# A change to a kernel

A Trainium2 kernel in raw Bass. Each change is traced through the code before it is run; then its result is given, and at the end why.

## The inputs

From the reference program:

~~~python
D_MODEL = 1024
BATCH = 1
SEQ = 256
DEPTH = 2
HEAD_DIM = 64
A_HEADS = 8
A_KV_HEADS = 2
A_GROUP = A_HEADS // A_KV_HEADS
A_WINDOW = 128
A_BLOCK = 128
A_BAND_BLOCKS = 3
B_HEADS = 8
GRID_W = 64
B_MAX_ROWS = 8
B_WIN_C = 16
B_QBLOCK_C = 16
B_KBAND_C = 32
FFN_HIDDEN = -(-8 * D_MODEL // (3 * 256)) * 256
ROPE_THETA = 10000.0
EPS = 1e-6
NEG = -1e30
A_Q_W = A_HEADS * HEAD_DIM
A_KV_W = A_KV_HEADS * HEAD_DIM
B_W = B_HEADS * HEAD_DIM
IN_WIDTHS = [A_Q_W, A_KV_W, A_KV_W, B_W, B_W, B_W, D_MODEL, D_MODEL]
IN_COLS = sum(IN_WIDTHS)
IN_SPLITS = np.cumsum(IN_WIDTHS)[:-1].tolist()
N_HEADS_A = 8
HEAD_DIM_A = 64
D_A = N_HEADS_A * HEAD_DIM_A
ATTN_PATTERNS = ((128, 1), (512, 4), (2048, 16))
ATTN_BLOCK = 128
NUM_BUCKETS = 32
MAX_DISTANCE = 2048
N_HEADS_M = 4
HEAD_DIM_M = 128
D_M = N_HEADS_M * HEAD_DIM_M
CONV_K = 4
MLSTM_CHUNK = 128
P_IN = 3 * D_A + 2 * D_M
D_FF = 2816
N_EXPERTS = 8
TOP_K = 2
D_FF_E = 3584
N_DENSE = (DEPTH + 1) // 2
N_MOE = DEPTH // 2
def setup_inputs(seed=0):
    out = dict(first_inputs(seed))
    for name, value in second_inputs(seed + 1).items():
        if name != "x":
            out[name + "_2"] = value
    return out
def setup_inputs(seed=0):
    import zlib
    import numpy as np
    out = dict(_drawn_inputs(seed))
    spreads = {}
    factors = {'attn_norm_g': 7.415,
     'q_norm_a': 8.0,
     'k_norm_a': 8.0,
     'sink_a': 8.0,
     'q_norm_b': 8.0,
     'k_norm_b': 8.0,
     'rel_bias_b': 2.836,
     'rel_bias_2': 3.507,
     'b_gate_2': 8.0,
     'conv_b_2': 8.0,
     'm_norm_g_2': 25.453,
     'router_b_2': 8.0}
    for name, (base, spread) in spreads.items():
        noise = np.random.default_rng([zlib.crc32(name.encode()), seed]).standard_normal(out[name].shape)
        drawn = base * np.exp(spread * noise) if base else spread * noise
        out[name] = __import__('jax').numpy.asarray(drawn.astype(out[name].dtype))
    for name, factor in factors.items():
        out[name] = (out[name] * factor).astype(out[name].dtype)
    return out
~~~

## The kernel

This version passes the check below. Parts that the changes do not touch are left out, as marked.

~~~python
import concourse.bass as bass
from concourse import mybir
from contextlib import ExitStack
import math
import numpy as np
NEG = -1e30
EPS = 1e-6
LN_EPS = 1e-5
ALPHA = 4.0 ** 0.25
NRAW = 3
NSET = 3
SLOT = 2048
# ... lines 13 to 117 left out
    def mark(self, *key):
        self.n += self.step
        self.value[key] = self.n
        return self.sem, self.step
    def at(self, *key):
        return self.sem, self.value[key] if self.counted else self.value.get(key, 0)
# ... lines 124 to 128 left out
        self.number, self.at, self.uses, self.emptied = {}, 0, [0] * 8, []
    def again(self):
        self.at, self.uses = 0, [0] * 8
# ... lines 132 to 159 left out
    def wait_ge(self, sem, value):
        return self
# ... lines 162 to 164 left out
    def wait_ge(self, sem, value):
        if self.passed.get(id(sem), 0) < value:
            self.passed[id(sem)] = value
            self.q.wait_ge(sem, value)
# ... lines 169 to 187 left out
        self.source, at = [], 0
# ... lines 189 to 201 left out
        self.place, self.before, self.turn = [], [], []
# ... lines 203 to 220 left out
def program(nc, x_d, pos_d, ws_d, vec_d, row_d, ln_d, rel_d, relb_d, rw_d, cst_d, one_d, lnc_d, out_d):
# ... lines 222 to 232 left out
    with ctx:
# ... lines 234 to 261 left out
        def at(name, offset, n, dt=f32):
            assert offset + n <= 22016
            return nc.alloc_sbuf_tensor_at(name, [128, n], dt, offset=arena_at + 4 * offset)
        U = at("U", 0, 7168)
# ... lines 266 to 310 left out
        sm = shelf(0, both + [("F", 2)])
        sm.update(shelf(48, [(n + a + str(t), c) for t in range(2) for a, h in (("a", 10), ("b", 16))
                             for n, c in (("hss", h), ("hms", h), ("hrs", h))]
                        + [(n + a + str(t), 8) for t in range(2) for a in "ab" for n in ("mx", "nm", "su", "es", "rz")]))
        sm.update(shelf(48, [(n + "c" + str(t), 8) for t in range(2) for n in ("mx", "nm", "su", "rz")]
                        + [(n, 8) for n in ("FL", "ab", "lg", "FN")]
                        + [(n + "m" + str(t), 4) for t in range(2) for n in ("mx", "nm", "gd", "nq", "rq", "ve", "rv")]
                        + [(n + "m" + str(t), c) for t in range(2) for n, c in (("st", 24), ("ag", 8))]
                        + [(n + str(t), 8) for t in range(2) for n in ("lo", "rk", "d")]
                        + [(n + str(t), 1) for t in range(2) for n in ("v1", "a1")]
                        + [("se", 16), ("most", 1), ("total", 1), ("off", 1), ("spread", 1)]))
        XV = X[:, :].rearrange("p (t n) -> p t n", t=2)
        HV = tuple(h[:, :].rearrange("p (k n) -> p k n", k=8) for h in (HH, HL))
        MV = tuple(h[:, :].rearrange("p (k n) -> p k n", k=8) for h in (MH, ML))
        FV = [v[:, :].rearrange("p (f n) -> p f n", f=22) for v in (FH, FL_)]
        EV = [v[:, :].rearrange("p (f n) -> p f n", f=28) for v in (EH, EL)]
        GV = [[v[:, 1024 * i:1024 * i + 1024].rearrange("p (k n) -> p k n", k=8) for v in (GH, GL)] for i in range(2)]
        bias_at = arena_at + 4 * 22016
        TURNED = (at("TURNED0", 20480, 1024)[:, :], BIAS[:, 2048:3072])
        NORMED = (at("NORMED0", 12288, 1024)[:, :], BIAS[:, 2048:3072])
        OA = [[v[:, :].rearrange("p (k n) -> p k n", k=4) for v in pair] for pair in (
            (at("OAH0", 4608, 1024, f32r), at("OAL0", 5632, 1024, f32r)),
            (nc.alloc_sbuf_tensor_at("OAH1", [128, 1024], f32r, offset=bias_at + 4 * 2048),
             at("OAL1", 20992, 1024, f32r)))]
        OB = [[v[:, :].rearrange("p (k n) -> p k n", k=4)
               for v in (at("OBH", 11264, 1024, f32r), at("OBL", 12288, 1024, f32r))],
              [v[:, 4:8, :] for v in HV]]
        QAT = [U[:, 768 * t:768 * t + 768] for t in range(2)]
        QBT = [U[:, 1536 + 1536 * t:3072 + 1536 * t] for t in range(2)]
        REL = at("REL", 4608, 48 * 64)
        QB0 = U[:, 6656:7168]
        def turned_rows(a, t):
            return {"a": (QT[:, 0:2048], PT[:, :]), "c": LB}[a][t]
        def turned_piece(a, c):
            return QBT[c // 2][:, 512 * (c % 2):512 * (c % 2) + 512] if a == "b" else PT[:, 512 * c:512 * c + 512]
        def backwards(v):
            return v.rearrange("p (a n) -> p a n", n=128)[:, :, ::-1]
        RULE, STEPS = U[:, 0:1024], U[:, 1024:2048]
        KD = LB[0]
        ROOM = (LB[1][:, 0:1280], LB[0][:, 512:1792])
        O2 = QT[:, 0:1024]
        XM, XC, ZT, QM, KM, VM, VT = [U[:, 1024 * i:1024 * i + 1024] for i in range(7)]
        RWV = RWS[:, :].rearrange("p (k i n) -> p k i n", k=8, i=2)
        IFT = PT[:, 1024:1280]
        BV = [VECS[:, VEC["qk_b"] + i:VEC["qk_b"] + i + 1] for i in range(4)]
        def vec(name, i):
            return VECS[:, VEC[name] + i:VEC[name] + i + 1]
        def weights(s, k, a, n):
            return tuple(w[:, 0:k * a * n].rearrange("p (k a n) -> p k a n", k=k, a=a)
                         for w in sets[stream.number[s] % NSET])
        signals = []
        def signal(name, step=1):
            signals.append(Signal(ctx.enter_context(nc.semaphore("s_" + name)), step))
            return signals[-1]
        landed = {n: ctx.enter_context(nc.semaphore("s_" + n)) for n in raws}
        x_in, cst_in, small_in = [signal(f"x{t}_in", 16) for t in range(2)], signal("cst_in", 16), signal("small_in", 16)
        ident_in, zeroed = signal("ident_in", 16), signal("zeroed")
        first_half, second_half = signal("first_half", 16), signal("second_half", 16)
        g_first, g_in, ln_in, bias_in = signal("g_first", 16), signal("g_in", 16), signal("ln_in", 16), signal("bias_in", 16)
        rel_in, masked = signal("rel_in", 16), signal("masked")
        scr_out, final_out, heavy_out = signal("scr_out", 16), signal("final_out", 16), signal("heavy_out", 16)
        totalled, centred, squared, spread = (signal(n) for n in ("totalled", "centred", "squared", "spread"))
        hi, lo, used = signal("hi"), signal("lo"), signal("used")
        pool_lo, last_quarter = signal("pool_lo"), signal("last_quarter")
        part = signal("part")
        square, mean, root, normed = signal("square"), signal("mean"), signal("root"), signal("normed")
        power = signal("power")
        scaled = signal("scaled")
        angle, trig, turns, gain = signal("angle"), signal("trig"), signal("turns"), signal("gain")
        hsquare, hsum, hmean, hroot, hnormed = (signal(n) for n in ("hsquare", "hsum", "hmean", "hroot", "hnormed"))
        cosine, sine, roped = signal("cosine"), signal("sine"), signal("roped")
        table = signal("table")
        top, raised, sinks_in, sink_exp, evened = (signal(n) for n in ("top", "raised", "sinks_in", "sink_exp", "evened"))
        merged, mixed = signal("merged"), signal("mixed")
        conved, tanhed, xc = signal("conved"), signal("tanhed"), signal("xc")
        zed, forget, forget_exp, decay, inputs, forgets = (
            signal(n) for n in ("zed", "forget", "forget_exp", "decay", "inputs", "forgets"))
        ruled = signal("ruled")
        guard_in, guard, weighed, quotient, ostat, oroot, onorm, turned = (
            signal(n) for n in ("guard_in", "guard", "weighed", "quotient", "ostat", "oroot", "onorm", "turned"))
        step, last_step = signal("step"), signal("last_step")
        router_split, gap, gap_exp, gate_done, chosen, tokens_in = (
            signal(n) for n in ("router_split", "gap", "gap_exp", "gate_done", "chosen", "tokens_in"))
        picked, choice_weight, added = signal("picked"), signal("choice_weight"), signal("added")
        addressed, sent_out, filled = signal("addressed"), signal("sent_out", 16), signal("filled", 16)
        rows_in = [signal(f"rows{i}_in", 16) for i in range(2)]
        part_out = [signal(f"part{i}_out", 16) for i in range(2)]
        choice_in = [signal(f"choice{i}_in", 16) for i in range(4)]
        blocked, blocks_out, hidden_done = signal("blocked"), signal("blocks_out", 16), signal("hidden_done")
        blocks_in = [signal(f"blocks{i}_in", 16) for i in range(2)]
        p_blocked = signal("p_blocked")
        p_out, p_in = ([signal(f"p_{n}{t}", 16) for t in range(2)] for n in ("out", "in"))
        flag, select, selr, yhi, ydone = (signal(n) for n in ("flag", "select", "selr", "yhi", "ydone"))
        groups = Groups(banks, *([ctx.enter_context(nc.semaphore(f"s_{n}{i}")) for i in range(8)]
                                 for n in ("full", "out")))
        full, out = groups.full, groups.out
        freed = {}
        until = [0]
        T, A, V, G, S = (Engine(q) for q in (nc.tensor, nc.scalar, nc.vector, nc.gpsimd, nc.sync))
        def t_mm(o, l, r, start, stop):
            return T.q.matmul(o, l, r, start=start, stop=stop)
        def t_mm3(o, l, r, start, stop):
            T.q.matmul(o, l[0], r[0], start=start, stop=False)
            T.q.matmul(o, l[0], r[1], start=False, stop=False)
            return T.q.matmul(o, l[1], r[0], start=False, stop=stop)
        def lo_of(s):
            return pool_lo if s in SECOND.values() else lo
        def t_weights(s, k):
            if s in SECOND.values() and k == 3:
                T.wait_ge(*last_quarter.at(s))
            else:
                T.wait_ge(*lo_of(s).at(s, k // stream.half[s]))
        def t_free(s, by):
            freed[stream.number[s]] = by
        def t_turn_x(b, t, unread=None):
            src = LB[0][:, 1024 * t:1024 * t + 1024] if b < 4 else XV[:, t, :]
            T.wait_ge(*ident_in.at())
            for c4 in range(2):
                room = groups.take(T, "h", b, t, c4)
                if unread and c4 == 0:
                    unread(room)
                if b == 4:
                    T.wait_ge(*out("dn", 1, t, c4))
                else:
                    T.wait_ge(*normed.at(b, t, c4))
                for c in range(4):
                    a = 512 * c4 + 128 * c
                    ins = T.q.transpose(room[:, 128 * c:128 * c + 128], src[:, a:a + 128], ident)
                ins.then_inc(*groups.fill("h", b, t, c4))
        def t_rows(room, s, t, lhs, ready, n, k0, step_k):
            w = weights(s, step_k, 1, n)
            for k in range(step_k):
                t_weights(s, k)
                T.wait_ge(*ready(k0 + k, t))
                ins = t_mm3(room[:, 0:n], [v[:, k0 + k, 128 * t:128 * t + 128] for v in lhs],
                            [v[:, k, 0, :] for v in w], k0 + k == 0, k0 + k == 7)
            return ins
# ... lines 448 to 676 left out
                        if turned:
                            weights_t = backwards(weights_t)
                        ins = t_mm(room[64 * p:64 * p + 64, 128 * c:128 * c + 128], v(2 * c + p, i), weights_t,
                                   i == 0, i == kts - 1)
            ins.then_inc(*groups.fill("to", l, a, t))
        def t_block_outputs(l, a, t, kts, v, ready, turned=False):
            room = groups.take(T, "to", l, a, t)
            P = turned_rows(a, t)[:, 0:1024 * kts].rearrange("p (b x q) -> p x b q", b=4, q=32)
            T.wait_ge(*p_in[t].at(l, a, 3))
            for c in range(4):
                for i in range(kts):
                    T.wait_ge(*ready(i))
                    for p in range(2):
                        weights_t = P[:, (2 * c + p) * kts + i]
                        if turned:
                            weights_t = weights_t[:, ::-1, ::-1]
                        ins = t_mm(room[64 * p:64 * p + 64, 128 * c:128 * c + 128].rearrange("p (b q) -> p b q", b=4),
                                   v(2 * c + p, i), weights_t, i == 0, i == kts - 1)
            ins.then_inc(*groups.fill("to", l, a, t))
        def t_turn_m(l, t):
            room = groups.take(T, "to", l, "m", t)
            T.wait_ge(*onorm.at(l, t))
            for c in range(4):
                ins = T.q.transpose(room[:, 128 * c:128 * c + 128], O2[:, 512 * t + 128 * c:512 * t + 128 * c + 128],
                                    ident)
            ins.then_inc(*groups.fill("to", l, "m", t))
        def t_fold(l, name, n, src, ready):
            for c2 in range(n // 256):
                room = groups.take(T, "fold", l, name, c2)
                for c in (2 * c2, 2 * c2 + 1):
                    for t in range(2):
                        for mark in ready(t):
                            T.wait_ge(*mark)
                        a = 256 * (c % 2) + 128 * t
                        ins = T.q.transpose(room[:, a:a + 128], src(t)[:, 128 * c:128 * c + 128], ident)
                ins.then_inc(*groups.fill("fold", l, name, c2))
        def t_normed(l):
            return lambda k, t: out("h", 2 * l, t, k // 4)
        def t_block_one(l):
            s = BASE[l]
            def kva(t):
                room = groups.take(T, "kva", l, t)
                t_row_groups(room, s + KVA, t, 2 * l, 256, 0, 8, t == 0).then_inc(*groups.fill("kva", l, t))
            t_first_products(s + QA, 2 * l, 512, [("qa", l, t) for t in range(2)], lambda: t_turn_x(2 * l, 1), kva)
            t_free(s + KVA, full("kva", l, 1))
            if l == 0:
                room = groups.take(T, "table")
                T.wait_ge(*small_in.at())
                t_mm(room[0:8, 0:384], PT[0:32, 384:392], PT[0:32, 0:384], True, True).then_inc(*groups.fill("table"))
            t_tokens(s + QB, HV, t_normed(l), 512, [("qb", l, t) for t in range(2)])
            t_tokens(s + KB, HV, t_normed(l), 512, [("kb", l, t) for t in range(2)])
            t_tokens(s + VB, HV, t_normed(l), 512, [("vb", l, t) for t in range(2)])
            t_fold(l, "qa", 512, lambda t: QAT[t][:, 0:512], lambda t: [roped.at(l, t, 0)])
            t_fold(l, "ka", 256, lambda t: KD[:, 256 * t:256 * t + 256], lambda t: [roped.at(l, t, 2)])
            def q_a(h, t):
                a = 256 * (h // 2) + 128 * t
                return QT[64 * (h % 2):64 * (h % 2) + 64, a:a + 128]
            def k_a(h):
                a = 1024 + 256 * (h // 4)
                return QT[64 * (h % 2):64 * (h % 2) + 64, a:a + 256]
            def ready_a(h):
                return [out("fold", l, "qa", h // 4), out("fold", l, "ka", 0)]
            t_gate(l, 0)
            t_scores(l, "a", 0, q_a, k_a, 256, ready_a)
            t_gate(l, 1)
            t_scores(l, "a", 1, q_a, k_a, 256, ready_a)
            t_gate(l, 2)
            t_fold(l, "qb", 512, lambda t: QBT[t][:, 0:512], lambda t: [hnormed.at(l, "b", t)])
            t_fold(l, "kb", 512, lambda t: QBT[t][:, 512:1024], lambda t: [hnormed.at(l, "b", t)])
            def q_b(h, t):
                a = 256 * (h // 2 % 2) + 128 * t
                return (QB0 if h < 4 else QT[:, 2048:2560])[64 * (h % 2):64 * (h % 2) + 64, a:a + 128]
            def k_b(h):
                a = 2560 + 256 * (h // 2)
                return QT[64 * (h % 2):64 * (h % 2) + 64, a:a + 256]
            def ready_b(h):
                return [out("fold", l, "qb", h // 4), out("fold", l, "kb", h // 4)]
            def v_a(h, i):
                return QAT[i][:, 640 + 64 * (h // 4):704 + 64 * (h // 4)]
            def v_b(h, i):
                return QBT[i][:, 1024 + 64 * h:1088 + 64 * h]
            def even(l, a, t, h):
                return evened.at(l, a, t, h // 4)
            t_gate(l, 3)
            t_scores(l, "b", 0, q_b, k_b, 256, ready_b)
            t_gate(l, 4)
            t_scores(l, "b", 1, q_b, k_b, 256, ready_b)
            t_gate(l, 5)
            t_block_outputs(l, "a", 0, 2, v_a, lambda i: out("kva", l, i))
            t_turn_p(l, "b", 0, 8, 2, even)
            t_gate(l, 6, (0,))
            t_outputs(l, "b", 0, 2, v_b, lambda i: out("vb", l, i), True)
            t_turn_p(l, "b", 1, 8, 2, even)
            t_gate(l, 6, (1,))
            t_block_outputs(l, "a", 1, 2, v_a, lambda i: out("kva", l, i))
            t_outputs(l, "b", 1, 2, v_b, lambda i: out("vb", l, i), True)
            t_gate(l, 7)
            t_mix(l)
            t_down(s + OUT, MV, lambda k, t: mixed.at(l, k), 8, "wo", l, 2, tail=lambda: t_turn_x(2 * l + 1, 0))
            t_feed_forward(l, s + HID, s + DOWN)
        def t_feed_forward(l, s_hidden, s_down):
            t_swiglu(s_hidden, HV, lambda k, t: out("h", 2 * l + 1, t, k // 4), F_CHUNKS, 2, l,
                     first=lambda: t_turn_x(2 * l + 1, 1))
            t_down(s_down, FV, lambda k, t: hidden_done.at(l, k // 4), 22, "dn", l, 2,
                   tail=lambda: t_turn_x(2 * l + 2, 0))
        def t_block_two(l):
            s = BASE[l]
            def pair(c):
                return [[(0, c_, HV, lambda k: [out("h", 2 * l, t, k // 4) for t in range(2)]) for c_ in range(2)]]
            t_first_products(s + V2, 2 * l, 512, [("v", l, t) for t in range(2)], lambda: t_turn_x(2 * l, 1),
                             lambda t: None)
            for c in range(2):
                t_features(s + Q2 + c, 8, 1, 256, pair(c), [("q", l, c)])
            for c in range(2):
                t_features(s + K2 + c, 8, 1, 256, pair(c), [("k", l, c)])
            def q_c(h, t):
                a = 256 * (h // 2) + 128 * t
                return QT[64 * (h % 2):64 * (h % 2) + 64, a:a + 128]
            def k_c(h):
                a = 1024 + 256 * (h // 2)
                return QT[64 * (h % 2):64 * (h % 2) + 64, a:a + 256]
            def v_c(h, i):
                return QT[:, 2048 + 512 * i + 64 * h:2112 + 512 * i + 64 * h]
            def ready_c(h):
                return [out("q", l, h // 4), out("k", l, h // 4)]
            t_scores(l, "c", 0, q_c, k_c, 128, ready_c)
            for c in range(2):
                t_features(s + XM2 + c, 8, 1, 256, pair(c), [("xm", l, c)])
            for c in range(2):
                t_features(s + Z2 + c, 8, 1, 256, pair(c), [("z", l, c)])
            t_scores(l, "c", 1, q_c, k_c, 256, ready_c)
            t_gate(l, 0)
            t_gate(l, 1)
            t_gate(l, 2, (0,))
            t_block_outputs(l, "c", 0, 1, v_c, lambda i: out("v", l, i), True)
            t_gate(l, 2, (1,))
# ... lines 813 to 857 left out
            for h2 in range(2):
# ... lines 859 to 861 left out
                for h in (2 * h2, 2 * h2 + 1):
                    o = 256 * (h % 2) + 128
                    ins = t_mm(room[:, o:o + 128], FNV[:, 0, h:h + 1].to_broadcast([128, 128]), ones, False, h % 2 == 1)
# ... lines 865 to 890 left out
        def t_router():
            def sixteen(k):
                return RWS[:, None, 16 * k:16 * k + 16].to_broadcast([128, 16, 16])
# ... lines 894 to 1058 left out
        def a_head_square(l, a, t):
            heads = 10 if a == "a" else 16
            src = QAT[t][:, 0:640] if a == "a" else QBT[t][:, 0:1024]
            for key in (("qa", l, t), ("kva", l, t)) if a == "a" else (("qb", l, t), ("kb", l, t)):
# ... lines 1063 to 1193 left out
        def a_block_one(l):
# ... lines 1195 to 1210 left out
            a_copy(QBT[0][:, 0:512], ("qb", l, 0), 512)
# ... lines 1212 to 1215 left out
            a_copy(QBT[0][:, 512:1024], ("kb", l, 0), 512)
            a_hi(s + VB + 2)
            a_hi(s + VB + 3)
            a_copy(QBT[0][:, 1024:1536], ("vb", l, 0), 512)
# ... lines 1220 to 1233 left out
            a_copy(QB0, ("fold", l, "qb", 0), 512, BV[2 * l], True)
            a_copy(QT[:, 2560:3072], ("fold", l, "kb", 0), 512, BV[2 * l + 1])
# ... lines 1236 to 1701 left out
        def v_head_norm(l, a, t):
            heads = 10 if a == "a" else 16
            vv = (QAT[t][:, 0:640] if a == "a" else QBT[t][:, 0:1024]).rearrange("p (h d) -> p h d", h=heads)
            V.wait_ge(*hroot.at(l, a, t))
            V.q.tensor_tensor(vv, vv, sm[f"hrs{a}{t}"][:, :, None].to_broadcast([128, heads, 64]),
                              ALU.mult).then_inc(*hnormed.mark(l, a, t))
        def v_cosines(l, t):
            if t == 1:
                V.wait_ge(*out("h", 2 * l, 1, 1))
            V.wait_ge(*hnormed.at(l, "a", t))
            V.wait_ge(*turns.at(l, t, 1, 1))
            for w, (h0, h1) in enumerate(((0, 8), (8, 10))):
                n = h1 - h0
                cg = CS[:, 256 * t + 128 * w:256 * t + 128 * w + 64]
                V.q.tensor_tensor(ROOM[t][:, 64 * h0:64 * h1].rearrange("p (h d) -> p h d", h=n),
                                  QAT[t][:, 64 * h0:64 * h1].rearrange("p (h d) -> p h d", h=n),
                                  cg[:, None, :].to_broadcast([128, n, 64]), ALU.mult).then_inc(*cosine.mark(l, t, w))
# ... lines 1719 to 1748 left out
        def v_even(l, a, t, n):
            su, rz = (sm[f"{x}{a}{t}"] for x in ("su", "rz"))
            for r in range(2):
# ... lines 1752 to 1760 left out
                V.q.tensor_tensor(P, P, rz[:, own][:, :, None].to_broadcast([128, 4, n]),
                                  ALU.mult).then_inc(*evened.mark(l, a, t, r))
        def v_even_blocks(l, a, t, n):
            su, kts = sm[f"su{a}{t}"], n // 128
            turned = PT[:, 0:8 * n].rearrange("p (b r x k) -> p r x b k", b=4, r=2, k=32)
            for r in range(2):
# ... lines 1767 to 1776 left out
                V.q.reciprocal(rz.rearrange("p (h i) -> p h i", h=4),
                               su[:, own][:, :, None].to_broadcast([128, 4, kts])).then_inc(*step.mark())
                V.wait_ge(*step.now())
                V.q.tensor_tensor(turned[:, r], P,
                                  rz[:, :, None, None].to_broadcast([128, 4 * kts, 4, 32]),
# ... lines 1782 to 1795 left out
                V.q.tensor_tensor(ML[:, 256 * f:256 * f + 256], GT[:, 512 * f:512 * f + 256],
                                  MH[:, 256 * f:256 * f + 256].bitcast(f32), ALU.subtract).then_inc(*mixed.mark(l, f))
            for j in range(4):
                v_lo(s + j + 2)
                for c in range(2):
                    f = 2 * j + c
                    g = GT[:, 512 * f:512 * f + 512]
                    V.wait_ge(*out("gate", l, f))
                    V.wait_ge(*full("mix", l, j, c))
                    V.q.scalar_tensor_tensor(g, g, 1.0, groups.bank("mix", l, j, c)[:, :], ALU.add,
                                             ALU.mult).then_inc(*groups.empty("mix", l, j, c))
                    V.wait_ge(*out("mix", l, j, c))
                    V.q.tensor_tensor(g[:, 0:256], g[:, 0:256], g[:, 256:512], ALU.add).then_inc(*merged.mark(l, f))
                rest_of(2 * j)
                if j == 3:
                    v_lo(s + 6)
                rest_of(2 * j + 1)
        def v_bias(l):
            V.wait_ge(*rel_in.at(l))
            V.wait_ge(*cst_in.at())
            for c in range(6):
                ins = V.q.tensor_tensor(BIAS[:, 512 * c:512 * c + 512].rearrange("p (a k) -> p a k", k=64),
                                        REL[:, 512 * c:512 * c + 512].rearrange("p (a k) -> p a k", k=64),
                                        CST[:, None, C_MB:C_MB + 64].to_broadcast([128, 8, 64]), ALU.add)
            ins.then_inc(*masked.mark(l))
        def v_block_one(l):
            s = BASE[l]
            v_lo(s + 2)
            v_turn_x(2 * l, 1)
            v_lo(s + KVA + 1)
            v_copy(QAT[1][:, 0:512], ("qa", l, 1), 512)
            v_lo(s + KVA + 2)
            v_copy(QAT[1][:, 512:768], ("kva", l, 1), 256)
            if l == 0:
                v_rope_tables()
                V.wait_ge(*full("table"))
                V.q.tensor_tensor(PT[0:8, 512:896], groups.bank("table")[0:8, 0:384], PT[0:8, 512:896],
                                  ALU.add).then_inc(*groups.empty("table"))
            v_lo(s + QB + 2)
            v_lo(s + QB + 3)
            v_copy(QBT[1][:, 0:512], ("qb", l, 1), 512)
            for t in range(2):
                v_head_sum(l, "a", t)
            v_lo(s + KB + 2)
            for t in range(2):
                v_head_norm(l, "a", t)
                v_cosines(l, t)
            v_lo(s + KB + 3)
            v_copy(QBT[1][:, 512:1024], ("kb", l, 1), 512)
            for t in range(2):
                v_rope(l, t)
            v_bias(l)
            v_lo(s + VB + 2)
            v_lo(s + VB + 3)
            v_copy(QBT[1][:, 1024:1536], ("vb", l, 1), 512)
            v_copy(QT[:, 512:1024], ("fold", l, "qa", 1), 512, 0.125)
            for t in range(2):
                v_head_sum(l, "b", t)
            sinks = ROW[:, 256 + 8 * l:264 + 8 * l]
            def bias_a(t):
                return lambda h: CST[:, C_MA + 256 * t:C_MA + 256 * t + 256]
            def bias_b(t):
                return lambda h: BIAS[:, 384 * h + 128 - 128 * t:384 * h + 384 - 128 * t]
            v_scores(l, "a", 0, 256, bias_a(0), sinks)
# ... lines 1860 to 1867 stand in the diff
            v_copy(QT[:, 3072:3584], ("fold", l, "kb", 1), 512, BV[2 * l + 1])
            v_gate(l, 2)
            v_even_blocks(l, "a", 1, 256)
            v_gate(l, 3)
            V.wait_ge(*masked.at(l))
            V.wait_ge(*p_out[0].at(l, "a", 1))
            v_scores(l, "b", 0, 256, bias_b(0))
            V.wait_ge(*p_out[1].at(l, "a", 1))
            v_scores(l, "b", 1, 256, bias_b(1))
            v_even(l, "b", 0, 256)
            v_gate(l, 4)
            v_turn_p(l, "b", 0, 8, 2)
            v_turn_o(l, "a", 0, OA[0])
            v_even(l, "b", 1, 256)
            v_gate(l, 5)
            v_turn_o(l, "b", 0, OB[0])
            v_turn_p(l, "b", 1, 8, 2)
            v_gate(l, 6)
            v_turn_o(l, "a", 1, OA[0])
            v_turn_o(l, "b", 1, OB[0])
            v_gate(l, 7)
            v_lo(s + MIX + 2)
            v_mix(l)
            v_down(s + OUT, 4, 2 * l + 1, "wo", l, 0.5)
            v_feed_forward(l, s + HID, s + DOWN)
        def v_conv(l, h):
            c, xm = XC[:, 256 * h:256 * h + 256], XM[:, 256 * h:256 * h + 256]
            def cw(j):
                return vec("conv_w", 16 * (l - 2) + 4 * j + h)
            V.wait_ge(*out("xm", l, h // 2))
            V.q.tensor_scalar(c, xm, cw(3), vec("conv_b", 4 * (l - 2) + h), ALU.mult, ALU.add).then_inc(*step.mark())
            for d in (1, 2, 3):
                V.wait_ge(*step.now())
                ins = V.q.scalar_tensor_tensor(c[:, d:256], xm[:, 0:256 - d], cw(3 - d), c[:, d:256], ALU.mult, ALU.add)
                ins.then_inc(*(step.mark() if d < 3 else conved.mark(l, h)))
        def v_conved(l, h):
            c = XC[:, 256 * h:256 * h + 256]
            V.wait_ge(*tanhed.at(l, h))
            V.q.scalar_tensor_tensor(c, KM[:, 256 * h:256 * h + 256], 1.0, c, ALU.add,
                                     ALU.mult).then_inc(*xc.mark(l, h))
        def v_block_two(l):
            s = BASE[l]
            v_turn_x(2 * l, 1)
            v_lo(s + V2 + 2)
            v_copy(QT[:, 2560:3072], ("v", l, 1), 512)
            v_lo(s + Q2 + 2)
            v_lo(s + Q2 + 3)
            v_copy(QT[:, 512:1024], ("q", l, 1), 512, 0.125, True)
            v_lo(s + K2 + 2)
            v_lo(s + K2 + 3)
            v_copy(QT[:, 1536:2048], ("k", l, 1), 512)
            if l == 2:
                V.wait_ge(*bias_in.at(2))
            v_scores(l, "c", 0, 128, lambda h: BIAS[:, 256 * h + 128:256 * h + 256])
            v_lo(s + XM2 + 2)
            v_lo(s + XM2 + 3)
            v_copy(XM[:, 512:1024], ("xm", l, 1), 512)
            v_even_blocks(l, "c", 0, 128)
            for c in range(2):
                v_lo(s + Z2 + c + 2)
                V.wait_ge(*out("z", l, c))
                z = ZT[:, 512 * c:512 * c + 512]
                V.q.tensor_scalar(z, z, 1.0, 0.5, ALU.add, ALU.mult).then_inc(*zed.mark(l, c))
            v_scores(l, "c", 1, 256, lambda h: BIAS[:, 256 * h:256 * h + 256])
# ... lines 1932 to 1956 left out
            V.q.tensor_tensor(IF, groups.bank("ift", l)[:, 0:16].rearrange("p (t n) -> p t n", t=2),
                              ROW[:, None, 272 + 8 * (l - 2):280 + 8 * (l - 2)].to_broadcast([128, 2, 8]),
# ... lines 1959 to 1962 left out
            def each(v):
                return v.rearrange("p t h -> p h t")[:, :, :, None].to_broadcast([128, 4, 2, 128])
            def every(v):
                return v[:, None, None, :].to_broadcast([128, 4, 2, 128])
# ... lines 1967 to 2034 left out
            for t in range(2):
# ... lines 2036 to 2039 left out
                V.q.tensor_tensor(o.rearrange("p (h d) -> p h d", h=4),
                                  groups.bank("pv", l, "m", t)[:, :].rearrange("p (h d) -> p h d", h=4),
                                  sm[f"rqm{t}"][:, :, None].to_broadcast([128, 4, 128]),
# ... lines 2043 to 2069 left out
            if l == 3:
                iota = CST[:, C_IOTA:C_IOTA + 8]
                V.q.tensor_tensor(EARLIER[:, :].rearrange("p (e j) -> p e j", e=8),
                                  iota[:, None, :].to_broadcast([128, 8, 8]),
                                  iota[:, :, None].to_broadcast([128, 8, 8]), ALU.is_gt).then_inc(*step.mark())
# ... lines 2075 to 2085 left out
        def v_chosen(t):
            logit, rank = sm[f"lo{t}"], sm[f"rk{t}"]
            V.wait_ge(*out("rt", t))
            other, own = logit[:, None, :].to_broadcast([128, 8, 8]), logit[:, :, None].to_broadcast([128, 8, 8])
# ... lines 2090 to 2163 left out
        def v_rows():
# ... lines 2165 to 2167 left out
            V.q.scalar_tensor_tensor(kept, pos, 128.0, CST[:, None, C_KEPT:C_KEPT + 8].to_broadcast([128, 2, 8]),
                                     ALU.is_le, ALU.mult).then_inc(*step.mark())
            V.q.tensor_tensor(rows, pos, CST[:, None, C_ROWS:C_ROWS + 8].to_broadcast([128, 2, 8]), ALU.add)
# ... lines 2171 to 2181 left out
        def v_addresses():
# ... lines 2183 to 2185 left out
            V.q.scalar_tensor_tensor(kept, pos, 128.0, CST[:, None, C_SENT:C_SENT + 8].to_broadcast([128, 2, 8]),
                                     ALU.is_le, ALU.mult).then_inc(*step.mark())
            V.q.tensor_tensor(rows, pos, CST[:, None, C_ROWS:C_ROWS + 8].to_broadcast([128, 2, 8]), ALU.add)
# ... lines 2189 to 2205 left out
        def v_choice_weights():
# ... lines 2207 to 2210 left out
            V.q.tensor_tensor(own, rows, PICK[:, 64:66][:, :, None].to_broadcast([128, 2, 8]), ALU.is_equal)
# ... lines 2212 to 2292 left out
                    V.q.scalar_tensor_tensor(o[:, c], o[:, c], rs[:, 0:1], BIAS[:, 1024 + 512 * h:1536 + 512 * h],
                                             ALU.mult, ALU.add).then_inc(*normed.mark(b, t, h))
        def vector_front():
            V.q.memset(PT[:, 1024:1536], 0.0).then_inc(*zeroed.mark())
            V.q.memset(PW, -0.5).then_inc(*power.mark())
            v_norm(0, 0, lambda h: V.wait_ge(*x_in[0].at()))
            v_at[0] = 1
            for i in range(2):
                V.wait_ge(*hi.at(0, i))
                V.q.tensor_tensor(sets[0][1][:, 1024 * i:1024 * i + 1024], raws["raw0"][:, 1024 * i:1024 * i + 1024],
                                  sets[0][0][:, 1024 * i:1024 * i + 1024].bitcast(f32),
                                  ALU.subtract).then_inc(*lo.mark(0, i))
                v_rest([d[:, 4 * i:4 * i + 4, 0:128] for d in HV],
                       groups.bank("h", 0, 0, i)[:, :].rearrange("p (c n) -> p c n", c=4), "h", 0, 0, i)
            v_lo(1)
            v_late_norm(0, lambda h: V.wait_ge(*x_in[1].at()))
            for l in range(2):
                v_block_one(l)
            V.wait_ge(*part.at("rw"))
            V.q.tensor_tensor(RWV[:, :, 1, :], RW[:, :].rearrange("p (k n) -> p k n", k=8),
                              RWV[:, :, 0, :].bitcast(f32), ALU.subtract).then_inc(*router_split.mark())
            for l in (2, 3):
                v_block_two(l)
            v_router()
            v_experts(0)
        def vector_rest():
            v_experts(1)
        def g_power(o, x):
            G.wait_ge(*power.at())
            return G.q.tensor_tensor(o, x, PW[:, 0:x.shape[1]], ALU.pow)
        def g_lo(b):
            n, c = SECOND[b], stream.number[SECOND[b]]
            half = stream.words[n] // 2
            wh, wl = sets[c % NSET]
            for i, c in enumerate((slice(0, half), slice(half, 3 * half // 2))):
                G.wait_ge(*hi.at(n, i))
                G.q.tensor_tensor(wl[:, c], raws[stream.place[n]][:, c], wh[:, c].bitcast(f32),
                                  ALU.subtract).then_inc(*pool_lo.mark(n, i))
        def g_norm(b):
            for t in range(2):
                G.wait_ge(*(spread.at(b) if b >= 8 and t == 1 else mean.at(b, t)))
                o, x = ("rs", "ms") if b < 4 else ("rv", "ve")
                g_power(sm[f"{o}{t}"], sm[f"{x}{t}"]).then_inc(*root.mark(b, t))
                if b in SECOND and t == 0:
                    g_lo(b)
        def g_turns(l):
            for j in range(2):
                G.wait_ge(*trig.at(j))
            G.wait_ge(*small_in.at())
            for t in range(2):
                for w in range(2):
                    g = ROW[:, 128 * l + 64 * w:128 * l + 64 * w + 64]
                    base = 256 * t + 128 * w
                    for hf in range(2):
                        a = base + 32 * hf
                        G.q.tensor_tensor(CS[:, a:a + 32], TRIG[:, 128 + 32 * t:160 + 32 * t],
                                          g[:, 32 * hf:32 * hf + 32], ALU.mult)
                        a = base + 64 + 32 * hf
                        ins = G.q.tensor_tensor(CS[:, a:a + 32], TRIG[:, 64 + 32 * t:96 + 32 * t],
                                                g[:, 32 - 32 * hf:64 - 32 * hf], ALU.mult)
                        if hf == 0:
                            ins.then_inc(*turns.mark(l, t, w, "sine"))
                            G.wait_ge(*turns.at(l, t, w, "sine"))
                            ins = G.q.tensor_scalar(CS[:, a:a + 32], CS[:, a:a + 32], -1.0, None, ALU.mult)
                        ins.then_inc(*turns.mark(l, t, w, hf))
# ... lines 2358 to 2363 stand in the diff
            G.wait_ge(*hnormed.at(l, "a", t))
            G.wait_ge(*turns.at(l, t, 1, 1))
            for w, (h0, h1) in enumerate(((0, 8), (8, 10))):
                n = h1 - h0
                xq = QAT[t][:, 64 * h0:64 * h1].rearrange("p (h d) -> p h d", h=n)
                t2 = ROOM[t][:, 640 + 64 * h0:640 + 64 * h1].rearrange("p (h d) -> p h d", h=n)
                sg = CS[:, 256 * t + 128 * w + 64:256 * t + 128 * w + 128]
                for hf in range(2):
                    G.q.tensor_tensor(t2[:, :, 32 * hf:32 * hf + 32], xq[:, :, 32 - 32 * hf:64 - 32 * hf],
                                      sg[:, None, 32 * hf:32 * hf + 32].to_broadcast([128, n, 32]),
                                      ALU.mult).then_inc(*sine.mark(l, t, w, hf))
        def pool_front():
            g_norm(0)
            G.wait_ge(*small_in.at())
            for i in (0, 2):
                G.q.tensor_scalar(BV[i], BV[i], 0.125, None, ALU.mult).then_inc(*gain.mark("qk", i))
            G.wait_ge(*out("table"))
            G.q.dma_start(scr, PT[0:8, 512:896]).then_inc(*scr_out.mark())
            for l in range(2):
                g_turns(l)
                for t in range(2):
                    g_head_norm(l, "a", t)
                for t in range(2):
# ... lines 2387 to 2392 stand in the diff
                g_hidden(l)
                if l == 0:
                    g_norm(2)
            b_gate = VECS[:, VEC["b_gate"]:VEC["b_gate"] + 32]
            G.q.tensor_scalar(b_gate, b_gate, 0.5, None, ALU.mult).then_inc(*gain.mark("gate"))
            for l in (2, 3):
                for t in range(2):
                    g_turn_p(l, "c", t, t + 1)
                for t in range(2):
                    G.wait_ge(*ostat.at(l, t))
                    g_power(sm[f"rvm{t}"], sm[f"vem{t}"]).then_inc(*oroot.mark(l, t))
                g_norm(2 * l + 1)
                if l == 2:
                    g_hidden(2)
                    g_norm(6)
                    G.wait_ge(*normed.at(6, 0, 1))
                    for e in range(2, 8):
                        G.q.dma_start(sent[128 * e:128 * e + 128, :], XV[:, 0, :]).then_inc(*filled.mark(e))
            g_parts()
        def g_hidden(l):
            for c, (c0, c1) in enumerate(F_CHUNKS):
                n = c1 - c0
                for t in range(2):
                    G.wait_ge(*blocked.at(l, c, t))
                    G.q.dma_start(bass.AP(blocks.tensor, 131072 * c + 128 * n * t, [[n, 128], [1, n]]),
                                  TB[t][:, 0:n]).then_inc(*blocks_out.mark(l, c, t))
                G.wait_ge(*blocks_out.at(l, c, 1))
                if c >= 2:
                    G.wait_ge(*hidden_done.at(l, c - 2))
                for a in range(4):
                    G.q.dma_start(TURNED[c % 2][32 * a:32 * a + 32, 0:2 * n].rearrange("p (b n) -> p b n", b=8),
                                  bass.AP(blocks.tensor, 131072 * c + n // 4 * a, [[n, 32], [32 * n, 8], [1, n // 4]])
                                  ).then_inc(*blocks_in[c % 2].mark(l, c, a))
        def g_rows(e):
            if e > 2:
                G.wait_ge(*full("gt", e - 1, 1))
            G.q.dma_start(GX[:, :], sent[128 * e:128 * e + 128, :]).then_inc(*rows_in[e % 2].mark(e))
        def g_turn_p(l, a, t, kts):
            w = 1024 * kts
            for g in range(2):
                G.wait_ge(*p_blocked.at(l, a, t, g))
                G.q.dma_start(bass.AP(turned_p.tensor, 262144 * t + w // 2 * g, [[w, 128], [1, w // 2]]),
                              LB[t][:, w // 2 * g:w // 2 * g + w // 2]).then_inc(*p_out[t].mark(l, a, g))
            G.wait_ge(*p_out[t].at(l, a, 1))
            if a == "a" and t == 0:
                G.wait_ge(*full("sc", l, "a", 1, 3))
            for b in range(4):
                G.q.dma_start(turned_rows(a, t)[32 * b:32 * b + 32, 0:w].rearrange("p (q n) -> p q n", q=4),
                              bass.AP(turned_p.tensor, 262144 * t + w // 4 * b,
                                      [[w, 32], [32 * w, 4], [1, w // 4]])).then_inc(*p_in[t].mark(l, a, b))
        def g_parts():
            G.wait_ge(*filled.at(7))
            G.wait_ge(*addressed.at())
            for i in range(4):
                G.q.indirect_dma_start(
                    out=sent, out_offset=bass.IndirectOffsetOnAxis(ap=SENT[:, i:i + 1], axis=0), in_=XV[:, i % 2, :],
                    in_offset=None, bounds_check=8 * 128 - 1, oob_is_err=False).then_inc(*sent_out.mark(i))
            for e in range(7):
                if e == 0:
                    G.wait_ge(*sent_out.at(3))
                    g_rows(2)
                elif e < 6:
                    g_rows(e + 2)
                for h in range(2):
# ... lines 2457 to 2571 left out
        before = [dict(e.passed) for e in engines]
# ... lines 2573 to 2621 left out
~~~

## The check

Each version is built for the chip and then run in the instruction-level simulator with its race detector on. The run must end, and the outputs must be finite and agree with the reference within bounds. A version can fail by a data race, a semaphore race, a deadlock, NaN or inf, wrong values, a read of memory that it has not written, or a refusal by the build. The simulator fills memory that was never written with NaN and refuses most reads of bytes that still belong to an earlier tile. The race detector takes semaphore waits and drains, with what follows from them, as order. Queue order serves between TensorE's matmuls and transposes, except in the row-tile case below; on another engine it does not order a compute instruction's write after an earlier compute instruction's read, whatever the distance. It also counts as data races, when nothing orders them, two engines on one PSUM bank and 32-partition quadrant, reads included; two matmuls from different row tiles of one tiling mode into one bank and quadrant; and two Pool instructions in which different Q7 cores both read or both write the same 16 partitions, the cores being counted from each operand's start partition. A wait on an engine's compute instruction covers its earlier compute instructions. Most reads of SBUF or PSUM bytes last written under another tensor's name are refused, padding included.

## Change 1, to the kernel above

~~~diff
--- before.py
+++ after.py
@@ -1860,8 +1860,6 @@
             v_gate(l, 0)
             v_gate(l, 1)
             v_even_blocks(l, "a", 0, 256)
-            for t in range(2):
-                v_head_norm(l, "b", t)
             v_scores(l, "a", 1, 256, bias_a(1), sinks)
             V.wait_ge(*gain.at("qk", 2 * l))
             v_copy(QT[:, 2048:2560], ("fold", l, "qb", 1), 512, BV[2 * l], True)
@@ -2358,6 +2356,11 @@
         def g_head_norm(l, a, t):
             G.wait_ge(*hmean.at(l, a, t))
             g_power(sm[f"hrs{a}{t}"], sm[f"hms{a}{t}"]).then_inc(*hroot.mark(l, a, t))
+        def g_head_scale(l, t):
+            v = QBT[t][:, 0:1024].rearrange("p (h d) -> p h d", h=16)
+            G.wait_ge(*hroot.at(l, "b", t))
+            G.q.tensor_tensor(v, v, sm[f"hrsb{t}"][:, :, None].to_broadcast([128, 16, 64]),
+                              ALU.mult).then_inc(*hnormed.mark(l, "b", t))
         def g_sines(l, t):
             if t == 1:
                 G.wait_ge(*out("h", 2 * l, 1, 1))
@@ -2387,6 +2390,8 @@
                     g_sines(l, t)
                 for t in range(2):
                     g_head_norm(l, "b", t)
+                for t in range(2):
+                    g_head_scale(l, t)
                 for t in range(2):
                     g_turn_p(l, "a", t, 2)
                 g_norm(2 * l + 1)
~~~

### Trace

1. Hunks in order.
   - Hunk 1 removes `v_head_norm(l, "b", t)`, t = 0, 1, from the vector queue. That drops two waits on `hroot`, two in-place scalings of `QBT[t][:, 0:1024]`, and two `hnormed` increments.
   - Hunk 2 adds `g_head_scale`: the same scaling on Pool, with operands `QBT[t]` and `hrsb{t}`, waiting on `hroot` and marking `hnormed`.
   - Hunk 3 calls it for t = 0, 1 after `g_head_norm(l, "b", t)` and before `g_turn_p(l, "a", t, 2)`.

2. Operand legality. `QBT[t][:, 0:1024]` is a slice of `U` in SBUF, 1024 fp32 columns. `v` is [128, 16, 64], and the scale is `sm["hrsb{t}"]`, 16 columns broadcast to [128, 16, 64]. No PSUM operand occurs, and a tensor_tensor mult is an ordinary Pool operation. Each core reads and writes its own 16 partitions. This closes.

3. Are the data in place? `a_head_square` handles the keys `("qb", l, t), ("kb", l, t)`. The names then run through `v_head_sum`, the mean and `g_head_norm`, which has `G.wait_ge(*hmean.at(l, a, t))`. Some middle lines are left out, but the old vector reader rested on the same `hroot` value. Pool reading its own `hrsb{t}` is guarded by `G.wait_ge(*hroot.at(l, "b", t))`. This closes as far as printed.

4. Did the removed vector position order something else? `REL` covers words 4608 to 7679, and `QB0` covers 6656 to 7167 of `U`. `a_copy(QB0, ("fold", l, "qb", 0), ...)` may overwrite `REL` while `v_bias` reads it. `v_bias(l)` precedes `v_head_sum(l, "b", t)` on the vector queue. The mean needs that sum, so a chain through `hmean` still covers `v_bias`, although the mean's own lines are left out.

5. How is `hnormed` counted? `signal("hnormed")` is one `Signal` with one semaphore. `mark` does `self.n += self.step` and `self.value[key] = self.n`. The value depends on the order in which the program text calls `mark`, not on the engine. Before the change all marks came from the vector program: (0,a,0)=1, (0,a,1)=2, (0,b,0)=3, (0,b,1)=4, then (1,a,0)=5, (1,a,1)=6, (1,b,0)=7, (1,b,1)=8. That matched its issue order.

6. After the change, two engines mark it. `vector_front` is a plain function that loops `for l in range(2): v_block_one(l)`, so it records both layers in one call. `pool_front` likewise records both layers in one call. The lines that call them are left out, so both orders need testing.

7. Vector program recorded first: (0,a,0)=1, (0,a,1)=2, (1,a,0)=3, (1,a,1)=4; then Pool gives (0,b,0)=5, (0,b,1)=6, (1,b,0)=7, (1,b,1)=8. At run time in layer 0 the vector engine adds 2 and Pool adds 2, so the semaphore stands at 4. TensorE in `t_fold(l, "qb", 512, ...)` waits on `hnormed.at(0, "b", 0)`, which is 5.

8. Can anything supply the fifth increment? The next vector marks are layer 1's. The vector queue must first pass `v_copy(QT[:, 2048:2560], ("fold", l, "qb", 1), ...)` of layer 0, which needs the very fold that TensorE is waiting to start. Pool's next ones are (1,b,·), behind `g_hidden(0)` and layer 1's means, all later than that fold. TensorE waits for 5, the vector engine waits for the fold, and Pool waits for later work. The cycle is closed.

9. Pool program recorded first: (0,b,0)=1, (0,b,1)=2, (1,b,0)=3, (1,b,1)=4, and (0,a,0)=5. The vector engine increments once in `v_head_norm(0, "a", 0)`. Then `v_cosines(0, 0)` waits on `hnormed.at(l, "a", t)`, value 5, with the semaphore at 1. Pool's `g_sines(0, 0)` also waits on 5, ahead of any `g_head_scale`. Both stop, so this order hangs too.

10. Could `at` soften this? It returns `self.value[key]` once counted, so the numbers above are the real waits. The `.get(key, 0)` branch serves only before counting; a counting pass uses the same recording order, so its table carries the same mismatch.

11. Remaining place: `g_turn_p(l, "a", t, 2)` follows the scalings on Pool and waits on `p_blocked`. It adds no separate fault.

12. Weighing. Operands and data chains hold as printed, but the shared `hnormed` numbering no longer matches run-time increments. In either whole-program recording order, layer 0 asks for a value that cannot arrive. The hang is independent of schedule and comes before any output. A semaphore race report is the lesser alternative, since two engines now increment one semaphore. The forecast is a deadlock.

Verdict before the run: it deadlocks (chance of passing: 4 in 100).

### Result

The version deadlocked.

~~~text
DeadlockException: Deadlock detected!
simulate(): machine quiescent with 53 timeline(s) still parked — deadlock:
  core 0 I-13771: parked on SemWait { wait: SyncWait { sync_type: semaphore, id: 225, ant_name: Some("s_full5"), wait_mode: sem_ge_imm, wait_value: Some(4), wait_reg: None }, receive_overhead_ns: 8 }
  core 0 I-16992: parked on SemWait { wait: SyncWait { sync_type: semaphore, id: 226, ant_name: Some("s_full6"), wait_mode: sem_ge_imm, wait_value: Some(4), wait_reg: None }, receive_overhead_ns: 7 }
[cut]
~~~

## Trying a fix

Steps 7 to 9 found this fault: `hnormed` numbers by recording order while two engines increment it. The cut message shows waits on `s_full5` and `s_full6` for 4, likely bank readers starved by it; it names no engine. Pool's marks need their own signal.

~~~diff
--- before.py
+++ after.py
@@ -380,4 +380,5 @@
         hsquare, hsum, hmean, hroot, hnormed = (signal(n) for n in ("hsquare", "hsum", "hmean", "hroot", "hnormed"))
         cosine, sine, roped = signal("cosine"), signal("sine"), signal("roped")
+        hscaled = signal("hscaled")
         table = signal("table")
         top, raised, sinks_in, sink_exp, evened = (signal(n) for n in ("top", "raised", "sinks_in", "sink_exp", "evened"))
@@ -742,6 +743,6 @@
             t_scores(l, "a", 1, q_a, k_a, 256, ready_a)
             t_gate(l, 2)
-            t_fold(l, "qb", 512, lambda t: QBT[t][:, 0:512], lambda t: [hnormed.at(l, "b", t)])
-            t_fold(l, "kb", 512, lambda t: QBT[t][:, 512:1024], lambda t: [hnormed.at(l, "b", t)])
+            t_fold(l, "qb", 512, lambda t: QBT[t][:, 0:512], lambda t: [hscaled.at(l, "b", t)])
+            t_fold(l, "kb", 512, lambda t: QBT[t][:, 512:1024], lambda t: [hscaled.at(l, "b", t)])
             def q_b(h, t):
                 a = 256 * (h // 2 % 2) + 128 * t
@@ -2361,5 +2362,5 @@
             G.wait_ge(*hroot.at(l, "b", t))
             G.q.tensor_tensor(v, v, sm[f"hrsb{t}"][:, :, None].to_broadcast([128, 16, 64]),
-                              ALU.mult).then_inc(*hnormed.mark(l, "b", t))
+                              ALU.mult).then_inc(*hscaled.mark(l, "b", t))
         def g_sines(l, t):
             if t == 1:
~~~

`hnormed` is left to the vector engine, 1 to 4 for the a heads of both layers; `hscaled` is Pool's alone, 1 to 4, and both folds wait on it. Either recording order then matches the increments. One semaphore more should fit: `s_full5` has id 225, so the eight `out` ones would end near 236 of 256. The risks are a left-out reader of the old b key, or an ordering that the vector scaling gave. Chance of passing: 85 in 100.

The patched version passed the check.

The pass bears out the numbering fault. In the simulator neither of the forecast's two risks, a left-out reader of the b key or lost order, showed. The patched version was not run on a chip. The patch cures the fault and keeps the whole scaling on Pool; it costs one semaphore. That the waits on `s_full5` and `s_full6` are starved bank readers stays a guess at left-out lines. No other printed place needs mending.

## Why change 1 failed

A wait value must count only increments that can have come by that wait. `mark` adds to one running total in recording order, so by the time the semaphore reaches a value that is waited on, the increments made must be those recorded up to that value. Before the change the vector queue alone marked `hnormed`, and its issue order protected the numbering. A chip would hang too (not run): the Trainium skill's page on debugging hangs lists unsatisfiable semaphore waits as a cause.

The trace in hindsight. The forecast of a deadlock was right. Steps 5 to 9 decided it, and their counts hold: 5 against 4 with the vector program recorded first, 5 against 1 with Pool first. Steps 3 and 4 rested partly on left-out mean lines, and step 6 on left-out call lines, which the two-way count made harmless. Step 10's claim that the counting pass uses the same recording order also rests on left-out lines. The patched version keeps the Pool scaling, so the operand and `REL` doubts of steps 2 to 4 are settled for the simulator. The shared semaphore that step 12 gives as a lesser fault is gone there, since `hnormed` and `hscaled` have one marking engine each.

To carry over. When an instruction that marks a running-count semaphore moves to another engine's queue, recount every key's value in recording order and compare it with the increments that each queue can have made, and those that it must have made, by that wait.
